# Placement of the PE filler matmuls and the lifetime of their PSUM scratch tile in `Plan.issue`

A Trainium2 kernel in Tile, reviewed for correctness before it was run.

## The reference

~~~python
import math
import jax, jax.numpy as jnp
from jax import lax
import numpy as np
D_MODEL = 1024
BATCH = 1
SEQ = 512
DEPTH = 2
DEC_BATCH = 1
DEC_SEQ = 64
PAST_LEN = 512
CHUNK = 64
C_CONV = D_MODEL // 2
CONV_WIDTH = 31
HEAD_DIM = 64
N_HEADS = (D_MODEL // 2) // HEAD_DIM
N_KV_HEADS = 2
GROUP = N_HEADS // N_KV_HEADS
ATTN_WIDTH = N_HEADS * HEAD_DIM
MIX_WIDTH = C_CONV + ATTN_WIDTH
N_IDX_HEADS = 8
IDX_DIM = 64
TOPK_MAX = 256
ROPE_THETA = 10000.0
QUERY_BLOCK = 128
D_FF = -(-8 * D_MODEL // (3 * 256)) * 256
IN_DIM = 2 * C_CONV + (N_HEADS + 2 * N_KV_HEADS) * HEAD_DIM + N_IDX_HEADS * IDX_DIM + IDX_DIM + N_IDX_HEADS
ALPHA = (2 * DEPTH) ** 0.25
BETA = (8 * DEPTH) ** -0.25
ATTN_SCALE = HEAD_DIM ** -0.5
IDX_SCALE = IDX_DIM ** -0.5
IDX_HEAD_SCALE = N_IDX_HEADS ** -0.5
LN_EPS = 1e-5
kernel_name = "hybrid_conv_dsa_stream_step"
def layer_norm(x, g, b):
    xf = x.astype(jnp.float32)
    mu = jnp.mean(xf, axis=-1, keepdims=True)
    var = jnp.mean(jnp.square(xf - mu), axis=-1, keepdims=True)
    y = (xf - mu) * lax.rsqrt(var + LN_EPS) * g.astype(jnp.float32) + b.astype(jnp.float32)
    return y.astype(x.dtype)
def rope(x, pos):
    half = x.shape[-1] // 2
    inv = ROPE_THETA ** (-jnp.arange(half, dtype=jnp.float32) / half)
    ang = pos.astype(jnp.float32)[:, None] * inv[None, :]
    cos = jnp.cos(ang)[None, :, None, :]
    sin = jnp.sin(ang)[None, :, None, :]
    xf = x.astype(jnp.float32)
    x1, x2 = xf[..., :half], xf[..., half:]
    return jnp.concatenate([x1 * cos - x2 * sin, x2 * cos + x1 * sin], axis=-1).astype(x.dtype)
def conv_mixer(u, conv_state, conv_w, conv_b, ln_g, ln_b):
    full = jnp.concatenate([conv_state.astype(u.dtype), u], axis=1)
    y = lax.conv_general_dilated(full, conv_w[:, None, :].astype(u.dtype), window_strides=(1,),
                                 padding='VALID', dimension_numbers=('NWC', 'WIO', 'NWC'),
                                 feature_group_count=C_CONV) + conv_b
    y = jax.nn.silu(layer_norm(y, ln_g, ln_b))
    return y, full[:, -(CONV_WIDTH - 1):]
def dsa_attention(q, k, v, qi, ki, wi, q_pos, topk):
    B, T = q.shape[0], q.shape[1]
    S = k.shape[1]
    qb = min(QUERY_BLOCK, T)
    nb = T // qb
    key_chunk = jnp.arange(S, dtype=jnp.int32) // CHUNK
    ki32 = ki.astype(jnp.float32)
    bidx = jnp.arange(B)[:, None, None]
    def block(args):
        q_b, qi_b, wi_b, pos_b = args
        q_chunk = pos_b // CHUNK
        admit = key_chunk[None, :] <= q_chunk[:, None]
        dots = jnp.einsum('bqhd,bsd->bqhs', qi_b.astype(jnp.float32), ki32) * IDX_SCALE
        score = jnp.einsum('bqh,bqhs->bqs', wi_b.astype(jnp.float32), jax.nn.relu(dots))
        score = jnp.where(admit[None], score, -jnp.inf)
        _, idx = lax.top_k(score, topk)
        valid = (idx // CHUNK) <= q_chunk[None, :, None]
        kg = k[bidx, idx].astype(jnp.float32)
        vg = v[bidx, idx].astype(jnp.float32)
        qg = q_b.reshape(B, qb, N_KV_HEADS, GROUP, HEAD_DIM).astype(jnp.float32)
        logits = jnp.einsum('bqgrd,bqkgd->bqgrk', qg, kg) * ATTN_SCALE
        logits = jnp.where(valid[:, :, None, None, :], logits, -jnp.inf)
        p = jax.nn.softmax(logits, axis=-1)
        o = jnp.einsum('bqgrk,bqkgd->bqgrd', p, vg)
        return o.reshape(B, qb, ATTN_WIDTH).astype(q.dtype)
    def split(a):
        return jnp.moveaxis(a.reshape((B, nb, qb) + a.shape[2:]), 1, 0)
    out = lax.map(block, (split(q), split(qi), split(wi), q_pos.reshape(nb, qb)))
    return jnp.moveaxis(out, 0, 1).reshape(B, T, ATTN_WIDTH)
def trunk_layer(x, conv_state, k_past, v_past, ki_past,
                w_in, conv_w, conv_b, cln_g, cln_b, w_o, ln1_g, ln1_b,
                w_gate_up, w_down, ln2_g, ln2_b):
    B, T, _ = x.shape
    past = k_past.shape[1]
    pos = jnp.arange(T, dtype=jnp.int32) + past
    sizes = (C_CONV, C_CONV, ATTN_WIDTH, N_KV_HEADS * HEAD_DIM, N_KV_HEADS * HEAD_DIM,
             N_IDX_HEADS * IDX_DIM, IDX_DIM, N_IDX_HEADS)
    points = [sum(sizes[:i + 1]) for i in range(len(sizes) - 1)]
    h = x @ w_in
    a, g, q, k, v, qi, ki, wi = jnp.split(h, points, axis=-1)
    u = a * jax.nn.sigmoid(g)
    conv_out, new_conv = conv_mixer(u, conv_state, conv_w, conv_b, cln_g, cln_b)
    q = rope(q.reshape(B, T, N_HEADS, HEAD_DIM), pos)
    k = rope(k.reshape(B, T, N_KV_HEADS, HEAD_DIM), pos)
    v = v.reshape(B, T, N_KV_HEADS, HEAD_DIM)
    qi = rope(qi.reshape(B, T, N_IDX_HEADS, IDX_DIM), pos)
    ki = rope(ki[:, :, None, :], pos)[:, :, 0]
    wi = wi * IDX_HEAD_SCALE
    k_all = jnp.concatenate([k_past.astype(k.dtype), k], axis=1)
    v_all = jnp.concatenate([v_past.astype(v.dtype), v], axis=1)
    ki_all = jnp.concatenate([ki_past.astype(ki.dtype), ki], axis=1)
    topk = min(TOPK_MAX, k_all.shape[1] // 4)
    attn_out = dsa_attention(q, k_all, v_all, qi, ki_all, wi, pos, topk)
    mix = jnp.concatenate([conv_out, attn_out], axis=-1) @ w_o
    x = layer_norm(ALPHA * x + mix, ln1_g, ln1_b)
    gate, up = jnp.split(x @ w_gate_up, 2, axis=-1)
    ffn = (jax.nn.silu(gate) * up) @ w_down
    x = layer_norm(ALPHA * x + ffn, ln2_g, ln2_b)
    return x, k, v, ki, new_conv
def setup_inputs(seed: int = 0) -> dict:
    key = jax.random.key(seed)
    ks = jax.random.split(key, 20)
    def nrm(k, shape, s):
        return jax.random.normal(k, shape, jnp.float32) * s
    return {
        "x_prompt": nrm(ks[0], (BATCH, SEQ, D_MODEL), 1.0),
        "x_sample": nrm(ks[1], (DEC_BATCH, DEC_SEQ, D_MODEL), 1.0),
        "cache_k": nrm(ks[2], (DEPTH, DEC_BATCH, PAST_LEN, N_KV_HEADS, HEAD_DIM), 1.0),
        "cache_v": nrm(ks[3], (DEPTH, DEC_BATCH, PAST_LEN, N_KV_HEADS, HEAD_DIM), 1.0),
        "cache_k_idx": nrm(ks[4], (DEPTH, DEC_BATCH, PAST_LEN, IDX_DIM), 1.0),
        "state_conv": nrm(ks[5], (DEPTH, DEC_BATCH, CONV_WIDTH - 1, C_CONV), 0.5),
        "w_in": nrm(ks[6], (DEPTH, D_MODEL, IN_DIM), D_MODEL ** -0.5),
        "conv_w": nrm(ks[7], (DEPTH, CONV_WIDTH, C_CONV), CONV_WIDTH ** -0.5),
        "conv_b": nrm(ks[8], (DEPTH, C_CONV), 0.02),
        "conv_ln_g": 1.0 + nrm(ks[9], (DEPTH, C_CONV), 0.02),
        "conv_ln_b": nrm(ks[10], (DEPTH, C_CONV), 0.02),
        "w_o": nrm(ks[11], (DEPTH, MIX_WIDTH, D_MODEL), MIX_WIDTH ** -0.5 * BETA),
        "ln1_g": 1.0 + nrm(ks[12], (DEPTH, D_MODEL), 0.02),
        "ln1_b": nrm(ks[13], (DEPTH, D_MODEL), 0.02),
        "w_gate_up": nrm(ks[14], (DEPTH, D_MODEL, 2 * D_FF), D_MODEL ** -0.5),
        "w_down": nrm(ks[15], (DEPTH, D_FF, D_MODEL), D_FF ** -0.5 * BETA),
        "ln2_g": 1.0 + nrm(ks[16], (DEPTH, D_MODEL), 0.02),
        "ln2_b": nrm(ks[17], (DEPTH, D_MODEL), 0.02),
    }
def reference(x_prompt, x_sample, cache_k, cache_v, cache_k_idx, state_conv,
              w_in, conv_w, conv_b, conv_ln_g, conv_ln_b, w_o, ln1_g, ln1_b,
              w_gate_up, w_down, ln2_g, ln2_b):
    Bp = x_prompt.shape[0]
    dt = x_prompt.dtype
    empty_kv = jnp.zeros((Bp, 0, N_KV_HEADS, HEAD_DIM), dt)
    empty_ki = jnp.zeros((Bp, 0, IDX_DIM), dt)
    zero_conv = jnp.zeros((Bp, CONV_WIDTH - 1, C_CONV), dt)
    hp, hs = x_prompt, x_sample
    kp, vp, kip, cp = [], [], [], []
    ksl, vsl, kisl, csl = [], [], [], []
    for l in range(DEPTH):
        w = (w_in[l], conv_w[l], conv_b[l], conv_ln_g[l], conv_ln_b[l], w_o[l],
             ln1_g[l], ln1_b[l], w_gate_up[l], w_down[l], ln2_g[l], ln2_b[l])
        hp, k1, v1, ki1, c1 = trunk_layer(hp, zero_conv, empty_kv, empty_kv, empty_ki, *w)
        hs, k2, v2, ki2, c2 = trunk_layer(hs, state_conv[l], cache_k[l], cache_v[l], cache_k_idx[l], *w)
        kp.append(k1); vp.append(v1); kip.append(ki1); cp.append(c1)
        ksl.append(k2); vsl.append(v2); kisl.append(ki2); csl.append(c2)
    return (hp, hs,
            jnp.stack(kp), jnp.stack(vp), jnp.stack(kip), jnp.stack(cp),
            jnp.stack(ksl), jnp.stack(vsl), jnp.stack(kisl), jnp.stack(csl))
_drawn_inputs = setup_inputs
def setup_inputs(seed=0):
    import zlib
    import numpy as np
    out = dict(_drawn_inputs(seed))
    spreads = {}
    factors = {'conv_b': 6.432, 'conv_ln_g': 8.0, 'conv_ln_b': 8.0, 'cache_k': 2.758}
    for name, (base, spread) in spreads.items():
        noise = np.random.default_rng([zlib.crc32(name.encode()), seed]).standard_normal(out[name].shape)
        drawn = base * np.exp(spread * noise) if base else spread * noise
        out[name] = __import__('jax').numpy.asarray(drawn.astype(out[name].dtype))
    for name, factor in factors.items():
        out[name] = (out[name] * factor).astype(out[name].dtype)
    return out
~~~

## The kernel before

This version passed the check below.

Parts that the change does not touch are left out, as marked.

~~~python
import heapq
import math
import re
import numpy as np
import concourse.bass as bass
import concourse.tile as tile
from concourse import mybir
from concourse._compat import with_exitstack
F32 = mybir.dt.float32
F32R = mybir.dt.float32r
AF = mybir.ActivationFunctionType
OP = mybir.AluOpType
PSUM = bass.MemoryType.PSUM
P = 128
D = 1024
KD = D // P
NP = 512
NS = 64
T = NP + NS
HT = T // 2
DEPTH = 2
PAST = 512
CC = 512
NCT = CC // P
CW = 31
PAD = CW - 1
HD = 64
NH = 8
IH = 8
DFF = 2816
NF = DFF // P
FH = NF // 2
LN_EPS = 1e-5
ALPHA = (2 * DEPTH) ** 0.25
ATTN_SCALE = HD ** -0.5
IDX_SCALE = HD ** -0.5
IDX_HEAD_SCALE = IH ** -0.5
TOPK_P = 128
TOPK_S = 144
NEG = -1e30
NOT_ADMITTED = -1e38
TAKEN = -3e38
TAKEN_BELOW = -2e38
PH = 8
CB = P // PH
PADS = 32 // PH
CIN = (NP + NS) // PH + 2 * PADS
COUT = CIN - PADS
CJ = 40 // PH
I_S = NP // PH + PADS
UW = PH * CIN
CWID = PH * COUT
WB = CWID // 2
O_CB, O_CG, O_CBE = 0, NCT * PH, NCT * PH + NCT
O_G1 = NCT * PH + 2 * NCT
O_B1, O_G2, O_B2 = O_G1 + KD, O_G1 + 2 * KD, O_G1 + 3 * KD
NPRM = O_G1 + 4 * KD
T_QI, T_GA, T_Q, T_K, T_V = 0, 4, 12, 16, 17
KW_M = HD + IH
PARTS = (8, 8, 6)
GA_FIRST = 2
SEL = ((128, 64, 192), (192, 128, 320), (320, 128, 448), (448, 128, 576))
FEED, CONVLN, TOPK, ATT1, TOPK2, ATT, CONV, NEXT = 0, 180000, 200000, 250000, 270000, 300000, 500, 1000000
class View:
    def __init__(self, tile, part, idx, real, runs=None):
        self.tile, self.part, self.idx, self.real, self._runs = tile, part, idx, real, runs
    def _new(self, part, idx, step):
        return View(self.tile, part, idx, lambda: step(self.real()), None if idx is not None else self.runs())
    def runs(self):
        if self._runs is None:
            i = np.unique(self.idx)
            cut = np.flatnonzero(np.diff(i) > 1)
            self._runs = list(zip(i[np.r_[0, cut + 1]].tolist(), (i[np.r_[cut, len(i) - 1]] + 1).tolist()))
        return self._runs
    def columns(self):
        return sum(b - a for a, b in self.runs()) if self.idx is None else self.idx.size
    def __getitem__(self, key):
        key = key if isinstance(key, tuple) else (key,)
        if self.idx is None:
            return self._new(self.part, None, lambda ap: ap[key])
        a, b, _ = key[0].indices(self.part[1] - self.part[0])
        return self._new((self.part[0] + a, self.part[0] + b), self.idx[key[1:]], lambda ap: ap[key])
    def rearrange(self, pattern, **sizes):
# ... lines 84 to 87 left out
        known, flat = dict(sizes), []
        for names, n in zip(sides[0][1:], self.idx.shape):
            rest = math.prod(known[x] for x in names if x in known)
            known.update({x: n // rest for x in names if x not in known})
            flat += names
        x = self.idx.reshape([known[x] for x in flat])
        x = x.transpose([flat.index(n) for names in sides[1][1:] for n in names])
        return self._new(self.part, x.reshape([math.prod(known[n] for n in names) for names in sides[1][1:]]), step)
    def bitcast(self, dt):
        return self._new(self.part, self.idx, lambda ap: ap.bitcast(dt))
    def unsqueeze(self, d):
        return self._new(self.part, np.expand_dims(self.idx, d - 1), lambda ap: ap.unsqueeze(d))
    def to_broadcast(self, shape):
        return self._new(self.part, np.broadcast_to(self.idx, shape[1:]), lambda ap: ap.to_broadcast(shape))
    def meets(self, part, runs):
        mine = self.runs()
        return (self.part[0] < part[1] and part[0] < self.part[1] and mine[0][0] < runs[-1][1]
                and runs[0][0] < mine[-1][1] and any(a < d and c < b for a, b in mine for c, d in runs))
    def covers(self, part, runs):
        mine = self.runs()
        return (self.part[0] <= part[0] and part[1] <= self.part[1]
                and all(any(a <= c and d <= b for a, b in mine) for c, d in runs))
class Held:
    def __init__(self, pool, shape, dt, tag, name, bufs):
        self.pool, self.shape, self.dt, self.tag, self.name, self.bufs = pool, list(shape), dt, tag, name, bufs
        self.place, self.ap, self.left, self.end, self.seen, self.turn = None, None, 0, 0.0, [], None
class Pool_:
    def __init__(self, pool, bufs, in_turn):
        self.pool, self.bufs, self.in_turn, self.count = pool, bufs, in_turn, {}
    def tile(self, shape, dt, tag=None, name=None, bufs=None):
        t = Held(self.pool, shape, dt, tag or name, name, bufs or self.bufs)
        if self.in_turn or t.tag in IN_TURN:
            t.turn = self.count[t.tag] = self.count.get(t.tag, -1) + 1
        idx = np.arange(math.prod(shape[1:])).reshape(shape[1:])
        return View(t, (0, shape[0]), idx, lambda: t.ap)
IN_TURN = ("pt", "a", "p", "r", "w", "tap")
class Op:
    __slots__ = ("engines", "method", "args", "kw", "prio", "cost", "table", "nbytes", "waits", "next", "tiles", "done", "seq", "generate")
class Recorder:
    def __init__(self, plan, *engines):
        self.plan, self.engines = plan, engines
    def __getattr__(self, method):
        return lambda *a, **k: self.plan.record(self.engines, method, a, k)
TABLES = {AF.Exp: "exp", AF.Silu: "silu", AF.Sigmoid: "sigmoid", AF.Sqrt: "sqrt"}
HOP, TABLE_LOAD, TABLE_LEAD = 0.2, 1.283, 0
class Plan:
# ... lines 134 to 139 left out
    def pool(self, ctx, name, bufs=1, in_turn=False, **kw):
        pool = ctx.enter_context(self.tc.tile_pool(name=name, bufs=1, **kw))
        if kw.get("space") == PSUM:
            self.psum.append(pool)
        elif kw:
            self.dram.append(pool)
        return Pool_(pool, bufs, in_turn)
    def record(self, engines, method, args, kw):
        op = Op()
        op.engines, op.method, op.args, op.kw, op.prio, op.seq = engines, method, args, kw, self.prio, len(self.ops)
        self.prio += 1
        op.next, op.done, op.table, op.nbytes, op.tiles, waits = [], None, None, 0, {}, set()
        views = [(v, i == 0) for i, v in enumerate(args) if isinstance(v, View)]
        views += [(v, n == "accum_out") for n, v in kw.items() if isinstance(v, View)]
        for v, write in views:
            t = v.tile
            op.tiles[id(t)] = t
            for who, part, runs, wrote in t.seen:
                if (write or wrote) and who is not op and v.meets(part, runs):
                    waits.add(who)
        for v, write in views:
            t = v.tile
            if write:
                t.seen = [x for x in t.seen if x[0] is op or not v.covers(x[1], x[2])]
            t.seen.append((op, v.part, v.runs(), write))
        op.waits = waits
# ... lines 166 to 169 left out
    def price(self, engine, op, views):
        if op.method == "dma_start":
            v = views[0][0]
            op.nbytes = 4 * v.columns() * (v.part[1] - v.part[0])
            src = [v for v, write in views if not write]
            op.generate = 0.63 if src and src[0].tile.pool not in self.dram else 0.45
            return 0.05
        outs = [v for v, w in views if w]
        ins = [v for v, w in views if not w]
        n = outs[0].columns()
        if engine == "tensor":
            if op.method == "transpose":
                return 0.107
            if n == 1:
                return 0.081
            slow = n if n >= P else (n + P) / 2
            return slow / 2400 * (1 if ins[0].tile.dt == F32R and ins[1].tile.dt == F32R else 4)
        psum = any(any(v.tile.pool is p for p in self.psum) for v, _ in views)
        if engine == "vector":
            if op.method in ("max", "match_replace"):
                n = max(v.columns() for v, _ in views)
            if op.method == "reciprocal":
                return 0.07 + 6.5 * n / 960
            if op.method == "tensor_scalar" and not psum:
                return (0.129 if any(isinstance(x, View) for x in op.args[2:4]) else 0.069) + n / 1920
            return 0.069 + n / 960 + (0.06 if op.method == "scalar_tensor_tensor" and not psum else 0)
        if engine == "scalar":
            op.table = TABLES.get(op.args[2])
            scaled = sum(isinstance(op.kw.get(k), View) for k in ("scale", "bias"))
            return 0.06 + n / 1200 + (0 if psum else 0.035) + (0.19 if scaled else 0) + 0
        if op.method == "memset":
            return 0.05 + n / 2400
        return 0.15 + n * (0.0033 if op.method == "tensor_copy" else 0.0021)
    def schedule(self):
        names = ("tensor", "vector", "scalar", "gpsimd", "sync")
        free = dict.fromkeys(names, 0.0)
        soon, ready = {e: [] for e in names}, {e: [] for e in names}
        places, parked, when, turns = {}, {}, {}, {}
        left = {op.seq: len(op.waits) for op in self.ops}
        dma = 0.0
        table, order = None, []
        def offer(op, t, engines=None):
            for e in engines or op.engines:
                heapq.heappush(soon[e], (t, op.prio, op.seq, op))
        def place(t):
            key = (id(t.pool), t.tag)
            ring = places.setdefault(key, [0.0] * t.bufs)
            i = min(range(t.bufs), key=ring.__getitem__)
            return key, i, ring[i] if t.turn in (None, turns.get(key, 0)) else math.inf
        for op in self.ops:
            for w in op.waits:
                w.next.append(op)
            if not op.waits:
                offer(op, 0.0)
        while len(order) < len(self.ops):
            now, e = math.inf, None
            for x in names:
                while soon[x] and soon[x][0][3].done is not None:
                    heapq.heappop(soon[x])
                while ready[x] and ready[x][0][2].done is not None:
                    heapq.heappop(ready[x])
                if ready[x] or soon[x]:
                    t = free[x] if ready[x] else max(free[x], soon[x][0][0])
                    if t < now:
                        now, e = t, x
            assert e, f"the plan is stuck: { {k[1]: len(v) for k, v in parked.items()} }"
            while soon[e] and soon[e][0][0] <= now:
                _, p, q, op = heapq.heappop(soon[e])
                if op.done is None:
                    heapq.heappush(ready[e], (p, q, op))
            if not ready[e]:
                continue
            op = heapq.heappop(ready[e])[2]
            if op.method == "dma_start" and dma > now + 3:
                offer(op, dma - 3)
                continue
            if len(op.engines) > 1:
                o = next(x for x in op.engines if x != e)
                if max(free[o], now) + op.cost[o] < now + op.cost[e]:
                    offer(op, max(free[o], now) + 0.01, (e,))
                    offer(op, now, (o,))
                    continue
            if e == "scalar" and op.table not in (None, table):
                near = [x for x in ready[e] if x[2].done is None and x[2].table in (None, table)
                        and x[0] < op.prio + TABLE_LEAD and all(t.place is not None or place(t)[2] <= now
                                                                for t in x[2].tiles.values())]
                if near:
                    heapq.heappush(ready[e], (op.prio, op.seq, op))
                    op = min(near)[2]
            new = [(t, *place(t)) for t in op.tiles.values() if t.place is None]
            late = max(new, key=lambda x: x[3], default=None)
            if late and late[3] > now:
                if late[3] < math.inf:
                    offer(op, late[3], (e,))
                else:
                    parked.setdefault(late[1], []).append((op, e))
                continue
            for t, key, i, _ in new:
                t.place = i
                places[key][i] = math.inf
                turns[key] = turns.get(key, 0) + 1
            free[e] = now + op.cost[e]
            if e == "scalar" and op.table not in (None, table):
                free[e] += TABLE_LOAD
                table = op.table
            end = free[e]
            if op.method == "dma_start":
                free[e] = now + op.generate
                dma = max(dma, free[e] + 0.65) + op.nbytes / 360e3
                end = dma + 0.7
            op.done = (now, end, e)
            order.append(op)
            for t in op.tiles.values():
                t.left -= 1
                t.end = max(t.end, end)
                if not t.left:
                    key = (id(t.pool), t.tag)
                    places[key][t.place] = t.end + HOP
                    for x, on in parked.pop(key, ()):
                        offer(x, t.end + HOP, (on,))
            for x in op.next:
                hop = 0.0 if x.engines == op.engines == ("tensor",) else 0.06 if x.engines == op.engines else HOP
                when[x.seq] = max(when.get(x.seq, 0.0), end + hop)
                left[x.seq] -= 1
                if not left[x.seq]:
                    offer(x, when[x.seq])
        return order
    def filled(self, order):
        free, ended, place_end, out = dict.fromkeys(("tensor", "vector", "scalar", "gpsimd", "sync"), 0.0), {}, {}, []
        late = {"tensor": 0.2, "vector": 0.09, "scalar": 0.1, "gpsimd": 0.2, "sync": 0.0}
        dma, table, begun = 0.0, None, False
        one = self.spacing(self.ops[-1], P, True)
        for op in order:
            e = op.done[2]
            t = free[e]
            for w in op.waits:
                if w.done[2] != e:
                    t = max(t, ended[w.seq] + 0.1)
                elif e != "tensor":
                    t = max(t, ended[w.seq] + 0.02)
            for x in op.tiles.values():
                last = place_end.get((id(x.pool), x.tag, x.place))
                if last and last[0] is not x:
                    t = max(t, last[1] + 0.1)
            if op.method == "dma_start":
                free[e] = t + op.generate
                dma = max(dma, free[e] + 0.65) + op.nbytes / 300e3
                end = dma + 1.2
            else:
                cost = op.cost[e]
                if e == "tensor":
                    views = [v for v in op.args if isinstance(v, View)]
                    cost = self.spacing(op, views[0].columns(), F32R not in (views[1].tile.dt, views[2].tile.dt))
                    n = int((t - free[e]) / (one + 0.08)) if t - free[e] > 0.4 else 0
                    if not begun:
                        n, begun = int((t - 1.0) / one), True
                    out += [None] * n
                if e == "scalar" and op.table not in (None, table):
                    t += TABLE_LOAD
                    table = op.table
                free[e] = t + cost
                end = t + cost + late[e]
            out.append(op)
            ended[op.seq] = end
            for x in op.tiles.values():
                key = (id(x.pool), x.tag, x.place)
                last = place_end.get(key)
                place_end[key] = x, max(end, last[1]) if last and last[0] is x else end
        return out
    def spacing(self, op, n, full):
        if op.method == "transpose":
            return 0.111
        if n == 1:
            return 0.16
        return 2 * max(0.111, 0.0065 + 0.000875 * n) if full else max(0.111, 0.0065 + 0.0004375 * n)
    def issue(self):
        nc = self.tc.nc
        take = lambda v: v.real() if isinstance(v, View) else v
        with self.tc.manual_schedule():
            idle = None
            for op in self.filled(self.schedule()):
                if op is None:
                    out, cols, ones = self.filler
                    if idle is None:
                        t = out
                        idle = t.pool.tile(t.shape, t.dt, tag=f"{t.tag}.0", name=t.name, bufs=1)
                    nc.tensor.matmul(idle[:, cols], take(ones), take(ones), start=True, stop=True)
                    continue
                for t in op.tiles.values():
                    if t.ap is None:
                        tag = f"{t.tag}.{t.place}"
                        t.ap = t.pool.tile(t.shape, t.dt, tag=tag, name=t.name, bufs=1)
                        if t.tag == self.filler[0].tag:
                            idle = t.ap
                engine = getattr(nc, op.done[2])
                getattr(engine, op.method)(*map(take, op.args), **{k: take(v) for k, v in op.kw.items()})
@with_exitstack
def stream_step(ctx, tc, ins, outs):
    ctx.enter_context(tc.nc.allow_low_precision(reason="float32r parts"))
    nc = Plan(tc)
    const = nc.pool(ctx, "const")
    state = nc.pool(ctx, "state")
    wp = nc.pool(ctx, "wp", 4)
    slot = nc.pool(ctx, "slot", in_turn=True)
    work = nc.pool(ctx, "work", 2)
    small = nc.pool(ctx, "small", 4)
    pb = nc.pool(ctx, "pb", 3, space=PSUM)
    pw = nc.pool(ctx, "pw", space=PSUM)
    dram = nc.pool(ctx, "dram", 2, space=bass.MemoryType.DRAM)
    X = state.tile([P, KD, T], F32, name="X")
    XH = state.tile([P, KD, T], F32R, name="XH")
    XL = state.tile([P, KD, T], F32R, name="XL")
    cos = const.tile([P, T], F32, name="cos")
    sin = const.tile([P, T], F32, name="sin")
    ident = const.tile([P, P], F32, name="ident")
    ones = const.tile([P, P], F32, name="ones")
    bias0 = const.tile([P, P], F32, name="bias0")
    eyes = const.tile([P, CB], F32, name="eyes")
    H = (slice(0, HT), slice(HT, T))
    class at:
        def __init__(self, p):
            self.p = p
        def __enter__(self):
            self.old = nc.prio
            nc.prio = self.p
        def __exit__(self, *a):
            nc.prio = self.old
    def f(x):
        return x.bitcast(F32)
    BANKS = {"b": 3, "a": 2, "p": 1}
    def bank(name, tag="b"):
        return pb.tile([P, 512], F32, tag=tag, name=name, bufs=BANKS[tag])
    def wide(name):
        return pw.tile([P, 1024], F32, tag="w", name=name)
    def sl(i, name, shape=(P, T), dt=F32R):
        return slot.tile(list(shape), dt, tag=f"s{i}", name=name)
    def tmp(name, tag, n=T, bufs=2):
        return work.tile([P, n], F32, tag=tag, name=name, bufs=bufs)
    def probs(name):
        return tmp(name, "r", T, 3)
    for h in range(2):
        for k in range(0, KD, 2):
            nc.sync.dma_start(X[:, k:k + 2, H[h]], ins["xT"][:, k:k + 2, H[h]])
    nc.sync.dma_start(cos, ins["cos"])
    nc.sync.dma_start(sin, ins["sin"])
    nc.sync.dma_start(ident, ins["ident"])
    nc.sync.dma_start(eyes, ins["eyes"])
    nc.gpsimd.memset(ones, 1.0)
    nc.filler = Held(pw.pool, [P, 1024], F32, "w", "idle", 1), slice(512 + WB, 512 + WB + P), ones
    nc.gpsimd.memset(bias0, 0.0)
    nc.gpsimd.memset(bias0[0:64, 64:128], NEG)
    for h in range(2):
        for k in range(KD):
            nc.scalar.activation(XH[:, k, H[h]], X[:, k, H[h]], AF.Copy)
            nc.vector.tensor_sub(XL[:, k, H[h]], X[:, k, H[h]], f(XH[:, k, H[h]]))
    def weight(src, n):
        raw = wp.tile([P, KD * P], F32, tag="raw", name="raw", bufs=2)
        hi = wp.tile([P, KD * P], F32R, tag="whi", name="whi")
        lo = wp.tile([P, KD * P], F32R, tag="wlo", name="wlo")
        nc.sync.dma_start(raw[:, :n], src)
        nc.scalar.activation(hi[:, :n], raw[:, :n], AF.Copy)
        nc.either.tensor_sub(lo[:, :n], raw[:, :n], f(hi[:, :n]))
        return hi, lo
    def products(ws, rhs, order="each", ms=None, cols=None, tags="ba", take=None):
        nk = len(rhs)
        ms = ms or [P] * len(ws)
        cols = cols or [H] * len(ws)
        out = [[None, None] for _ in ws]
        def mm3(i, k, h):
            hi, lo = ws[i]
            m, c = ms[i], cols[i][h]
            for j, (a, b) in enumerate(((hi, 0), (hi, 1), (lo, 0))):
                nc.tensor.matmul(out[i][h][:m, :c.stop - c.start], a[:, k * m:(k + 1) * m], rhs[k][b][:, c],
                                 start=(k == 0 and j == 0), stop=(k == nk - 1 and j == 2))
        if order == "each":
            for i in range(len(ws)):
                for h in range(len(cols[i])):
                    out[i][h] = bank("prod", tags[h])
                    for k in range(nk):
                        mm3(i, k, h)
        else:
            for h in range(2):
                for i in range(len(ws)):
                    out[i][h] = bank("prod", ("bbb", "aap")[h][i])
                steps = [(i, k) for i in range(len(ws)) for k in range(nk)]
                if order == "first":
                    steps.sort(key=lambda x: x[1])
                for i, k in steps:
                    mm3(i, k, h)
                if take:
                    for i in range(len(ws)):
                        take(i, h, out[i][h])
        return out
    xs = [(XH[:, k, :], XL[:, k, :]) for k in range(KD)]
    class Moments:
        def __init__(self, s1, s2, count, n, tiles, dst):
            self.s, self.count, self.n, self.tiles, self.dst = (s1, s2), count, n, tiles, dst
            self.m = n // tiles
        def stats(self):
            m, tiles, count = self.m, self.tiles, self.count
            ps = wide("stats")
            for b, c in ((0, 496), (1, 504)):
                for i in range(tiles):
                    nc.tensor.matmul(ps[:m, c + i:c + i + 1], self.s[b][:, i * m:(i + 1) * m], ones[:, 0:1],
                                     start=True, stop=True)
            self.st = st = small.tile([P, 2, 8], F32, tag="st", name="st", bufs=2)
            msq = small.tile([P, 8], F32, tag="msq", name="msq", bufs=2)[:m, :tiles]
            nmu, rstd = st[:m, 0, :tiles], st[:m, 1, :tiles]
            nc.vector.tensor_scalar(nmu, ps[:m, 496:496 + tiles], -1.0 / count, None, op0=OP.mult)
            nc.vector.tensor_mul(msq, nmu, nmu)
            nc.vector.scalar_tensor_tensor(rstd, ps[:m, 504:504 + tiles], 1.0 / count, msq,
                                           op0=OP.mult, op1=OP.subtract)
            nc.vector.tensor_scalar(rstd, rstd, 0.0, LN_EPS, op0=OP.max, op1=OP.add)
            nc.scalar.activation(rstd, rstd, AF.Sqrt)
            nc.vector.reciprocal(rstd, rstd)
        def spread(self, b):
            m, tiles, n, dst = self.m, self.tiles, self.n, self.dst[b]
            per = tiles if tiles == 3 else tiles // 2
            ps = wide("spread")
            for i in range(tiles):
                o = 512 * (i // per) + i % per * m
                nc.tensor.matmul(ps[:, o:o + m], self.st[:m, b, i:i + 1].to_broadcast([m, P]), ident[:m, :m], start=True, stop=True)
            for a in range(0, n, per * m):
                nc.scalar.activation(dst[:, a:a + per * m], ps[:, a // (per * m) * 512:][:, :per * m], AF.Copy)
    class Sums:
        def __init__(self):
            self.s1 = slot.tile([P, UW], F32, tag="u0", name="s1")[:, :T]
            self.s2 = slot.tile([P, UW], F32, tag="u1", name="s2")[:, :T]
        def add(self, m, h, last=False):
            x = X[:, m, H[h]]
            a, b = self.s1[:, H[h]], self.s2[:, H[h]]
            if m == 0:
                ps = bank("shift")
                nc.tensor.matmul(ps[:, :HT], ones, x, start=True, stop=True)
                nc.vector.scalar_tensor_tensor(x, ps[:, :HT], -1.0 / P, x, op0=OP.mult, op1=OP.add)
                if h == 0:
                    self.c = slot.tile([P, UW], F32, tag="u2", name="shift")[:, :T]
                nc.scalar.activation(self.c[:, H[h]], ps[:, :HT], AF.Copy, scale=-1.0 / P)
                nc.gpsimd.tensor_copy(a, x)
                nc.scalar.activation(b, x, AF.Square)
                return
            eng = nc.vector if last else nc.gpsimd
            sq = probs("sq")[:, :HT]
            nc.scalar.activation(sq, x, AF.Square)
            eng.tensor_add(a, a, x)
            eng.tensor_add(b, b, sq)
        def norm(self, prm, og, ob, h, last):
            x = lambda k: X[:, k, H[h]]
            nmu, rstd = dst = [tmp(x, x, HT) for x in ("nmu", "rstd")]
# ... lines 519 to 532 left out
    def residual(prm, wsrc, nk, rhs, og, ob, alpha, last=False):
# ... lines 534 to 548 left out
        warm = small.tile([P, 1], F32, tag="warm", name="warm", bufs=2)
        for k in (nk // 2 - 1, nk - 1):
            nc.scalar.activation(warm, f(rhs[k][0][:, T - 1:T]), AF.Sqrt, bias=ones[:, 0:1], scale=0.0)
        def finish(i, h, ps):
            with at(urgent + 300 * h + 50 * i):
# ... lines 554 to 556 left out
        products(ws, rhs, "last", take=finish)
    def rope(ps, out, rows=P, cols=H, pieces=((0, 0, T),)):
        a = cols[0].start
        h = tmp("rope_h", "rope_h")[:, :T - a]
        hs = tmp("rope_s", "rope_s")[:, :T - a]
        for p, c in zip(ps, cols):
            d, n = slice(c.start - a, c.stop - a), c.stop - c.start
            if rows == P:
# ... lines 565 to 575 left out
    LO, UP = slice(0, 64), slice(64, 128)
    HALF = (LO, UP)
    def layer(l):
# ... lines 579 to 584 left out
        def convolve(c):
            wv = slot.tile([P, PH, CJ * PH], F32, tag="wv", name="wv")
            nc.sync.dma_start(wv, ins["cw"][l, c])
            v = slot.tile([P, PH, CIN], F32, tag=f"c{c}", name=f"v{c}")
            ud = dram.tile([P, PH, CIN], F32, tag="ud", name="ud")
# ... lines 590 to 593 left out
            for b in range(PH):
                sw = tmp("taps", "tap", CJ * P)
                shape = [P, CJ * PH, CB]
                nc.gpsimd.tensor_mul(sw.rearrange("p (a b) -> p a b", b=CB), eyes.unsqueeze(1).to_broadcast(shape),
                                     wv[:, b, :].unsqueeze(2).to_broadcast(shape))
                o = b // 4 * 512 + b % 4 * COUT
                for j in range(CJ):
                    nc.tensor.matmul(ps[:, o:o + COUT], sw[:, j * P:(j + 1) * P], v[:, b, j:j + COUT],
                                     start=(j == 0), stop=(j == CJ - 1))
            y = slot.tile([P, PH, COUT], F32, tag=f"u{c}", name=f"y{c}")
# ... lines 604 to 608 left out
        def convolved(c, y):
            byph = slot.tile([P, PH, COUT], F32, tag=f"c{c}", name=f"c{c}")
            yd = dram.tile([P, PH, COUT], F32, tag="yd", name="yd")
# ... lines 612 to 615 left out
        def conv_sums():
# ... lines 617 to 620 left out
            for c in range(4):
                acc = cs[c]
                if c == 0:
                    shift = slot.tile([P, UW], F32, tag="u0", name="cshift")[:, :CWID]
                    ps = wide("cshift")
                    for h in range(2):
                        nc.tensor.matmul(ps[:, 512 * h:512 * h + WB], ones, acc[:, h * CWID // 2:(h + 1) * CWID // 2],
                                         start=True, stop=True)
                    for h in range(2):
# ... lines 630 to 633 left out
                if c == 1:
                    s1 = slot.tile([P, UW], F32, tag="u1", name="cs1")[:, :CWID]
# ... lines 636 to 638 left out
                if c == 2:
                    s2 = slot.tile([P, UW], F32, tag="u2", name="cs2")[:, :CWID]
# ... lines 641 to 645 left out
        def glu(c, pg, pa):
            u = slot.tile([P, PH, CIN], F32, tag=f"u{c}", name=f"u{c}")
# ... lines 648 to 665 left out
        def params():
            prm.append(slot.tile([P, NPRM], F32, tag="prm", name="prm"))
# ... lines 668 to 678 left out
        def index_queries(j):
            ps = products([wl(T_QI + j)], xs, cols=[one], tags="bb")[0]
            rope(ps, qs[j], cols=one, pieces=((0, 0, NP - P), (NP - NS, NP - P, NS)))
        for j in (0, 1):
            index_queries(j)
        ps = products([weight(ins["w_kw"][l], KD * KW_M)], xs, ms=[KW_M], tags="bb")[0]
        wt = tmp("wt", "sg")
        for h in range(2):
            nc.scalar.activation(wt[64:72, H[h]], ps[h][64:72, :HT], AF.Copy)
        ki = rope(ps, sl(12, "ki", dt=F32), 64)
        nc.sync.dma_start(outs["ki"][l], ki[0:64, :])
        for j in (2, 3):
# ... lines 691 to 696 left out
        wtok = small.tile([P, 32], F32, tag="wtok", name="wtok", bufs=1)
# ... lines 698 to 700 left out
        def score(i):
            a, n, s = SEL[i]
            whole = slot.tile([P, max(s, 2 * P)], F32, tag=f"sel{i}", name=f"sel{i}")
# ... lines 704 to 709 left out
            for j in range(IH // 2):
                q = qs[j][:, a - P:a - P + n]
                ps = [bank("dots", "a") for _ in HALF]
                for c in range(0, s if i < 3 else NP, 256):
                    for e, r in enumerate(HALF):
                        d = slice(c, min(c + 256, s))
                        nc.tensor.matmul(ps[e][:n, d], q[r], ki[r, d], start=True, stop=i < 3)
                        if i == 3:
                            nc.tensor.matmul(ps[e][:, d], qs[j][r, NP - P:], kps[r, d], start=False, stop=True)
                for e in range(2):
                    h = 2 * j + e
# ... lines 721 to 739 left out
        def take_best(tiles):
            for r in range(TOPK_S // 8):
                for i in tiles:
# ... lines 743 to 748 left out
                    m8 = small.tile([P, 8], F32, tag=f"m8{i}", name="m8", bufs=1)
# ... lines 750 to 758 left out
        b3 = slot.tile([P, 4 * P], F32, tag="bias3", name="bias3")
# ... lines 760 to 773 left out
        ps = products([wl(T_K)], xs, tags="bb")[0]
        kt = rope(ps, sl(8, "kt", dt=F32))
        nc.sync.dma_start(outs["k"][l], kt)
        ps = products([wl(T_V)], xs, tags="bb")[0]
# ... lines 778 to 781 left out
        vt = slot.tile([P, 5, P], F32, tag="vt", name="vt")
# ... lines 783 to 787 left out
        nc.scalar.activation(vt[0:NS, 4, :], pn[:NS, :P], AF.Copy)
        qs = [rope(products([wl(T_Q + j)], xs, tags="bb")[0], sl(4 + j, f"q{j}", dt=F32)) for j in range(4)]
        qsm = slot.tile([P, 4 * NS], F32, tag="qsm", name="qsm")
        for j in range(4):
            nc.gpsimd.tensor_copy(qsm[:, j * NS:(j + 1) * NS], qs[j][:, NP:])
        vp = slot.tile([P, 4, P], F32, tag="vp", name="vp")
# ... lines 794 to 799 left out
        def logits(t, us):
            s = (t + 1) * P if t < 4 else PAST + NS
            if us[0] == 0:
                state_[t] = (small.tile([P, NH], F32, tag="sums", name="sums", bufs=2),
                             small.tile([P, NH], F32, tag="mx", name="mx", bufs=2),
# ... lines 805 to 831 left out
        def values(t, u, pr):
# ... lines 833 to 853 left out
            if t == 4:
                nc.tensor.matmul(pv, ptn[:NS], vt[:NS, 4, :], start=False, stop=True)
            if u % 4 != 3:
                return
            po = state_["po"]
            rs = small.tile([P, 4], F32, tag="rs", name="rs", bufs=2)
# ... lines 860 to 883 left out
        def attend(ts):
            ahead = []
            for t in ts:
                for u in range(0, NH if t < 4 else NH // 2, 2):
                    ahead += logits(t, (u, u + 1))
                    while len(ahead) > 2:
                        values(*ahead.pop(0))
            for x in ahead:
# ... lines 892 to 964 left out
_OUTS = {
# ... lines 966 to 968 left out
def _layout(x_prompt, x_sample, cache_k, cache_v, cache_k_idx, state_conv, w_in, conv_w, conv_b, conv_ln_g,
# ... lines 970 to 972 left out
    a["xT"] = x.T.reshape(KD, P, T).transpose(1, 0, 2)
    def tiles(w, cols):
        w = w[:, :, cols]
        return w.reshape(DEPTH, -1, P, len(cols) // P, P).transpose(0, 3, 2, 1, 4).reshape(DEPTH, len(cols) // P, P, -1)
    qi0, ki0 = 2 * CC + 512 + 256, 2 * CC + 512 + 256 + 512
    cols = list(range(qi0, ki0))
    ga = []
    for c in range(NCT):
# ... lines 981 to 986 left out
    kv = list(range(q0 + 512, q0 + 512 + 256))
    a["w_in"] = np.concatenate([tiles(w_in, np.array(cols)), tiles(w_in, np.array(ga + qs + kv))], axis=1)
    a["w_kw"] = w_in[:, :, ki0:].reshape(DEPTH, KD, P, KW_M).transpose(0, 2, 1, 3).reshape(DEPTH, P, KD * KW_M)
    heads = [0, 4, 1, 5, 2, 6, 3, 7]
# ... lines 991 to 1000 left out
    a["prm"] = np.concatenate([
        np.tile(conv_b.reshape(DEPTH, NCT * PH, CB), (1, 1, PH)).transpose(2, 0, 1),
# ... lines 1003 to 1020 left out
    a["eyes"] = np.tile(np.eye(CB, dtype=np.float32), (PH, 1))
# ... lines 1022 to 1029 left out
def build(shapes):
    import concourse.bacc as bacc
    nc = bacc.Bacc("TRN2", target_bir_lowering=False, num_devices=1)
    ins = {k: nc.dram_tensor(f"in_{k}", s, F32, kind="ExternalInput").ap() for k, s in shapes.items()}
    outs = {k: nc.dram_tensor(f"out_{k}", s, F32, kind="ExternalOutput").ap() for k, s in _OUTS.items()}
# ... lines 1035 to 1037 left out
def kernel(**inputs):
    from concourse.bass_utils import run_bass_kernel_spmd
    arrays = _layout(**{k: np.asarray(v) for k, v in inputs.items()})
    nc = build({k: v.shape for k, v in arrays.items()})
    r = run_bass_kernel_spmd(nc, [{f"in_{k}": v for k, v in arrays.items()}], core_ids=[0])
    o = {k: np.asarray(r.results[0][f"out_{k}"]) for k in _OUTS}
# ... lines 1044 to 1053 left out
~~~

## The change

The planner pads idle stretches of the tensor engine with dummy matmuls so that the PE clock stays up. The dummies write spare columns of whichever wide PSUM tile is current. This version counts the dummies that are due and holds them back while an accumulation group in a wide tile is open, issuing them once the group's `stop` matmul has gone out. It also creates the first scratch tile ahead of the loop, not at the first dummy.

~~~diff
--- before.py
+++ after.py
@@ -345,17 +345,20 @@
     def issue(self):
         nc = self.tc.nc
         take = lambda v: v.real() if isinstance(v, View) else v
         with self.tc.manual_schedule():
-            idle = None
+            t, cols, ones = self.filler
+            idle, due, group = t.pool.tile(t.shape, t.dt, tag=f"{t.tag}.0", name=t.name, bufs=1), 0, False
             for op in self.filled(self.schedule()):
                 if op is None:
-                    out, cols, ones = self.filler
-                    if idle is None:
-                        t = out
-                        idle = t.pool.tile(t.shape, t.dt, tag=f"{t.tag}.0", name=t.name, bufs=1)
+                    due += 1
+                while due and not group:
                     nc.tensor.matmul(idle[:, cols], take(ones), take(ones), start=True, stop=True)
+                    due -= 1
+                if op is None:
                     continue
+                if op.method == "matmul" and op.args[0].tile.tag == self.filler[0].tag:
+                    group = not op.kw["stop"]
                 for t in op.tiles.values():
                     if t.ap is None:
                         tag = f"{t.tag}.{t.place}"
                         t.ap = t.pool.tile(t.shape, t.dt, tag=tag, name=t.name, bufs=1)
~~~

## The check

The check is the build for the chip, then a run in the instruction-level simulator with its race detector on. The run must end, and the outputs must be finite and agree with the reference within bounds. The ways it can end:

A. it passes
B. a data race: two accesses to the same memory (SBUF, PSUM or DRAM) that nothing orders, a PSUM bank conflict among them
C. a semaphore race: a wait that different increments can meet, or an increment or clear that is not ordered with a wait and can change what the wait sees
D. deadlock or hang: instructions wait on each other for ever, whether the build finds the cycle, the simulator stops, or the run times out
E. NaN or inf turns up in an output or on the way
F. wrong values: finite, but they differ from the reference by more than the check allows
G. a read of memory that was never written or still holds another tile's data, or an access out of bounds
H. the build refuses the kernel: no space, an operand or instruction that the hardware rules do not allow, or a check of the builder such as low-precision accumulation
I. the chip stops the program with an error

## The review, before the run

The edit touches only `issue`. `schedule()` and `filled()` are unchanged, so every real instruction keeps its engine, its place and its relative order. Only the positions of the dummies, and the moment of one `tile()` call, can differ.

**Accumulation bits in the wide tile (highest risk).**
- CIN = 80, COUT = 76, CWID = 608 and WB = 304, so the dummies write columns 816:944. That range lies in the second bank of the `[P, 1024]` tile.
- The convolution writes `o = b // 4 * 512 + b % 4 * COUT`, so blocks b = 4..7 use columns 512:816 of that same bank.
- The Trainium skill's PSUM page says a starting matmul clears the written-bits of the whole 2 KiB bank over the quadrants it writes. A dummy between j = 0 and j = 4 of such a block would therefore lose the partial sum.
- The new gate prevents this. `group` becomes True after j = 0..3 and False after j = 4, because `stop=(j == CJ - 1)`.
- The other visible wide users (`stats`, `spread`, `cshift`) pass `start=True, stop=True`, so they leave `group` False.

**Is one boolean enough?**
- The tag "w" has one slot, so two wide tiles cannot be open together.
- Inside one convolution tile, matmul j is offered at the moment j−1 ends, because the tensor-to-tensor hop is 0.0. It also has a smaller `prio` than any matmul of block b+1, so blocks do not interleave.
- Matmuls to "b", "a" and "p" banks may fall between, but they do not touch the flag and use other banks.

**Counting dummies.**
- With no group open, `due` goes 0→1, one matmul is issued, `due` returns to 0, and `continue` follows. This is the old stream exactly.
- With a group open, `due` grows. The `while due and not group` loop at the top of the next iteration after the stop matmul drains it before that operation is issued.
- `group` cannot change inside the `while`, and `due` falls on each trip, so the loop ends. Dummies left over at the end are dropped harmlessly.

**Which tile receives late dummies.**
- `idle = t.ap` still follows the newest wide tile, in the iteration of that tile's first operation.
- Drained dummies go out before the next operation allocates anything. They hit the tile whose group has just closed, never one already replaced.

**Early creation of `idle`.**
- No wide tile can be created earlier, so the order within `w.0` is unchanged.
- It is written first as before. `filled` inserts `int((t - 1.0) / one)` dummies before the first tensor operation, with `one` about 0.24 µs. The input DMAs put that operation several microseconds in, so the count is positive.
- `take(ones)` needs the tile of `ones` to exist. Its `memset` is planned at the start on GpSimd, and the first dummy is no earlier than before.

**Ordering against readers.**
- A delayed dummy may now sit between the stop matmul and the copy out of the bank. It shares the bank but not the columns.
- Tile orders same-bank accesses within a tensor, so the reader waits for the dummy, and a later dummy waits for the reader. All waits point backwards in one emitted order, so no cycle arises.
- No visible reader of a wide tile reaches columns 816:944. `spread` ends at 816, and the statistics sit at 496:512.

**Python details.**
- `t` is rebound by the inner loop but is not needed again. `cols` and `ones` are not rebound.
- `op.args[0]` is a View for every visible matmul, and `.tile.tag` is the unsuffixed "w", which equals `self.filler[0].tag`.
- `op.kw["stop"]` would raise KeyError if a wide matmul lacked the keyword. Every visible matmul names it.

**Numerics and uninitialised reads.** Dummies multiply `ones` by `ones`, their results are unread, and real operands are untouched.

**Least trust:** `op.kw["stop"]`, because some call sites are left out. After that comes any unseen wide user that reads columns 816:944. The previous version already placed dummies there and passed.

Chances: A 94%, B 1%, C 0.5%, D 1%, E 0.5%, F 1.5%, G 0.5%, H 1%, I 0%.
Forecast: A

## The result

The version passed the check.

## An earlier try

An earlier version of this change read memory that it had not written, or went out of bounds:

~~~text
RuntimeError: Attempt to read data for psum tensor spread_3620 (id: 197) accessed memory that's potentially conflicting with
  - spread_3410 (line 361, id: 189)
~~~

From that version to this one:

~~~diff
--- before.py
+++ after.py
@@ -340,27 +340,30 @@
         if op.method == "transpose":
             return 0.111
         if n == 1:
             return 0.16
         return 2 * max(0.111, 0.0065 + 0.000875 * n) if full else max(0.111, 0.0065 + 0.0004375 * n)
     def issue(self):
         nc = self.tc.nc
         take = lambda v: v.real() if isinstance(v, View) else v
         with self.tc.manual_schedule():
-            idle = None
+            t, cols, ones = self.filler
+            idle, due, group = t.pool.tile(t.shape, t.dt, tag=f"{t.tag}.0", name=t.name, bufs=1), 0, False
             for op in self.filled(self.schedule()):
                 if op is None:
-                    out, cols, ones = self.filler
-                    if idle is None:
-                        t = out
-                        first = idle = t.pool.tile(t.shape, t.dt, tag=f"{t.tag}.0", name=t.name, bufs=1)
-                    nc.tensor.matmul(idle[:, cols], take(ones), take(ones), start=idle is first, stop=True, skip_group_check=True)
+                    due += 1
+                while due and not group:
+                    nc.tensor.matmul(idle[:, cols], take(ones), take(ones), start=True, stop=True)
+                    due -= 1
+                if op is None:
                     continue
+                if op.method == "matmul" and op.args[0].tile.tag == self.filler[0].tag:
+                    group = not op.kw["stop"]
                 for t in op.tiles.values():
                     if t.ap is None:
                         tag = f"{t.tag}.{t.place}"
                         t.ap = t.pool.tile(t.shape, t.dt, tag=tag, name=t.name, bufs=1)
                         if t.tag == self.filler[0].tag:
                             idle = t.ap
                 engine = getattr(nc, op.done[2])
                 getattr(engine, op.method)(*map(take, op.args), **{k: take(v) for k, v in op.kw.items()})
 @with_exitstack
~~~

## Why

The dummies write columns 816:944 of the current wide PSUM tile, in the second bank of that tile. They must not read stale bytes, break an open sum in that bank, or land in a tile that has given up the slot.

**Stale bytes.** The earlier try decides this point. Put side by side, the two diffs show that it differed from the passing version before the change only in `first = idle`, `start=idle is first` and `skip_group_check=True`.
- From the second wide tile on, its dummies ran with start false. Such a matmul may add to what is in PSUM, so it counts as a read.
- The simulator stopped at a read of `spread_3620` over bytes that still belonged to `spread_3410`.
- The visible readers of a spread tile take only columns that `start=True` matmuls have written. Columns 816:944 are written by dummies alone. The message does not name the reading instruction, but the dummy is the only visible candidate.
- The version that passed issues `nc.tensor.matmul(idle[:, cols], take(ones), take(ones), start=True, stop=True)`, which overwrites and reads nothing back.

**Open sums.** `start=True` has its own price. The Trainium skill's page "PSUM — Partial Sum Buffer" says that it clears the written-bits of the whole 2 KiB bank in the quadrants written, though not the data.
- Convolution blocks b = 4..7 accumulate in columns 512:816 of the bank the dummies use. A dummy between j = 0 and j = 4 would make the next tap overwrite the sum.
- The line `group = not op.kw["stop"]` closes the gate after j = 0..3 and opens it after j = 4. `while due and not group` then issues what was held back.
- Blocks already closed keep their data, and the next block starts with `start=(j == 0)`.
- The other visible wide matmuls have start and stop both true, so they leave the gate open.

**The right tile.** Tag "w" has one slot. Held dummies are drained at the top of the iteration after the stop matmul, before any operation of that iteration creates a tile. They therefore reach the tile whose group has just closed. `idle = t.ap` moves them on only when a newer wide tile exists.

**Counting.** `due` rises by one per `None` and falls by one per dummy, and `group` cannot change inside the `while`, so the loop ends. The finished build also shows that every wide matmul carries a `stop` keyword, the left-out call sites included.

**Slips that could break it (not run):**
- Setting `group` from every matmul, without the tag test, would let a stop in a "b" or "a" bank open the gate in the middle of a convolution block.
- Omitting `due -= 1` would make the loop endless.

**What the evidence does not settle:**
- The version before the change also passed, with `start=True` and no gate. No dummy fell inside a second-bank group in that schedule. No run shows the gate ever holding a dummy back.
- One boolean would not describe two wide groups open at once. The argument against interleaved blocks rests on `prio` and the zero hop. It assumes that all taps of a block become ready together, and the lines that fill `v` are left out.
- Whether `skip_group_check` mattered by itself is not run.

## On a chip

The simulator pass does not show that the dummies do their job on silicon: the skill's TensorE page says the clock falls back after an idle window of about 3.4 µs, and holding dummies back moves them later. That the bank-wide clearing of bits also holds on trn2 rests on the measurements of the PSUM page. Nothing shown runs this kernel on a chip.

## The review in hindsight

The forecast was right. Its main step was counting columns: the dummies at 816:944 share a bank with blocks b = 4..7, and `stop=(j == CJ - 1)` drives the gate. The check that held dummies drain before the next operation creates a tile was needed too.

There are two gaps. The line on uninitialised reads rests on the dummies multiplying `ones` by `ones`, on their results being "unread" and on real operands being untouched. It does not ask whether a dummy itself reads. `start=True` is what makes it a pure write, and the earlier try failed with start false on later tiles. That question could have been answered from the matmul line.

The review also says "The new gate prevents this", without drawing the consequence that the version before passed with no gate. The danger was real by the rules but not shown to occur in this schedule.

The KeyError on `op.kw["stop"]` was a fair place for the least trust, and the run closed it.

## What to carry to other kernels

When throwaway matmuls share a PSUM tile with real work, check both settings of `start`. False lets the matmul add to, and so read, whatever the slot last held; true clears the written-bits of the whole bank in the quadrants it writes, so it must stay outside every open accumulation group there. If dummies are deferred, confirm that they drain before the slot passes to another tile. When the version without a new guard also passed, do not take the pass as proof that the guard was ever used.
